# A change to a kernel

A Trainium2 kernel in Tile. Each change is traced through the code before it is run; then its result is given, and at the end why.

## The inputs

From the reference program:

~~~python
D_MODEL = 1024
BATCH = 1
SEQ = 256
DEPTH = 2
GRID_W = 64
CTX_LEN = 256
HEAD_DIM = 64
N_MIXERS = 4
GROUP_W = D_MODEL // N_MIXERS
HEADS = GROUP_W // HEAD_DIM
KV_HEADS_A = HEADS // 2
KV_HEADS_D = HEADS // 2
DIFF_DIM = HEAD_DIM // 2
WINDOW = 128
BLOCK_Q = 128
NA_ROWS = 8
NA_COLS = 16
ROPE_BASE = 10000.0
N_EXPERTS = 16
N_EXPERT_GROUPS = 4
EXPERTS_PER_GROUP = N_EXPERTS // N_EXPERT_GROUPS
TOP_K = 2
D_EXPERT = D_MODEL // 2
MOE_BLOCK = 256
ADA_CHUNKS = 6
EPS = 1e-6
NEG = -1e30
F32 = jnp.float32
COL_SIZES = (HEADS * HEAD_DIM, KV_HEADS_A * HEAD_DIM, KV_HEADS_A * HEAD_DIM,
             HEADS * HEAD_DIM, HEADS * HEAD_DIM, HEADS * HEAD_DIM,
             HEADS * 2 * DIFF_DIM, HEADS * 2 * DIFF_DIM, HEADS * HEAD_DIM,
             HEADS * HEAD_DIM, KV_HEADS_D * HEAD_DIM, KV_HEADS_D * HEAD_DIM)
D_IN = sum(COL_SIZES)
kernel_name = "hybrid_headgroup_diffusion_moe_trunk"
_drawn_inputs = setup_inputs
def setup_inputs(seed: int = 0) -> dict:
    key = jax.random.key(seed)
    ks = jax.random.split(key, 23)
    D = D_MODEL
    def nrm(k, shape, s):
        return jax.random.normal(k, shape, jnp.float32) * s
    def gain(k, shape):
        return 1.0 + 0.02 * jax.random.normal(k, shape, jnp.float32)
    return {
        "x": nrm(ks[0], (BATCH, SEQ, D), 1.0),
        "c": nrm(ks[1], (BATCH, D), 1.0),
        "ctx": nrm(ks[2], (BATCH, CTX_LEN, D), 1.0),
        "c_ctx": nrm(ks[3], (D,), 1.0),
        "ada_w": nrm(ks[4], (DEPTH, D, ADA_CHUNKS * D), 0.25 * D ** -0.5),
        "ada_b": nrm(ks[5], (DEPTH, ADA_CHUNKS * D), 0.02),
        "norm_mix_g": gain(ks[6], (DEPTH, D)),
        "norm_ffn_g": gain(ks[7], (DEPTH, D)),
        "w_in": nrm(ks[8], (DEPTH, D, D_IN), D ** -0.5),
        "qk_g_win": gain(ks[9], (DEPTH, 2, HEAD_DIM)),
        "qk_g_na": gain(ks[10], (DEPTH, 2, HEAD_DIM)),
        "qk_g_diff": gain(ks[11], (DEPTH, 2, DIFF_DIM)),
        "qk_g_gqa": gain(ks[12], (DEPTH, 2, HEAD_DIM)),
        "sink_win": nrm(ks[13], (DEPTH, HEADS), 0.5),
        "rpb_na": nrm(ks[14], (DEPTH, HEADS, 2 * NA_ROWS - 1, 2 * NA_COLS - 1), 0.1),
        "lambda_diff": nrm(ks[15], (DEPTH, 4, DIFF_DIM), 0.1),
        "out_gain": gain(ks[16], (DEPTH, D)),
        "w_out": nrm(ks[17], (DEPTH, D, D), D ** -0.5),
        "router_w": nrm(ks[18], (D, N_EXPERTS), D ** -0.5),
        "router_b": nrm(ks[19], (N_EXPERTS,), 0.01),
        "w_gate": nrm(ks[20], (DEPTH, N_EXPERTS, D, D_EXPERT), D ** -0.5),
        "w_up": nrm(ks[21], (DEPTH, N_EXPERTS, D, D_EXPERT), D ** -0.5),
        "w_down": nrm(ks[22], (DEPTH, N_EXPERTS, D_EXPERT, D), D_EXPERT ** -0.5),
    }
def setup_inputs(seed=0):
    import zlib
    import numpy as np
    out = dict(_drawn_inputs(seed))
    spreads = {}
    factors = {'norm_mix_g': 5.553,
     'norm_ffn_g': 3.436,
     'qk_g_win': 8.0,
     'qk_g_na': 8.0,
     'qk_g_diff': 8.0,
     'qk_g_gqa': 8.0,
     'sink_win': 8.0,
     'rpb_na': 6.792,
     'lambda_diff': 4.655,
     'out_gain': 8.0}
    for name, (base, spread) in spreads.items():
        noise = np.random.default_rng([zlib.crc32(name.encode()), seed]).standard_normal(out[name].shape)
        drawn = base * np.exp(spread * noise) if base else spread * noise
        out[name] = __import__('jax').numpy.asarray(drawn.astype(out[name].dtype))
    for name, factor in factors.items():
        out[name] = (out[name] * factor).astype(out[name].dtype)
    return out
~~~

## The kernel

This version passes the check below. Parts that the changes do not touch are left out, as marked.

~~~python
import math
from contextlib import ExitStack, nullcontext
import numpy as np
import concourse.bass as bass
import concourse.tile as tile
from concourse import mybir
from concourse.ap import dram_disjoint_views
from concourse.masks import make_identity
F32 = mybir.dt.float32
F32R = mybir.dt.float32r
F16 = mybir.dt.float16
BF16 = mybir.dt.bfloat16
I32 = mybir.dt.int32
AF = mybir.ActivationFunctionType
OP = mybir.AluOpType
AX = mybir.AxisListType
D = 1024
L = 2
SEQ = 256
CTX = 256
D_IN = 2560
NE = 16
FF = 512
EPS = 1e-6
NEG = -1e30
CAPS = (96, 64)
NA = 3
NC = (0, 5)
ND = 1
NB = ((4, 5, 7, 3, 6, 8, 2, 1, 0), (1, 3, 4, 0, 5, 2, 6, 7, 8))
PK = dict(c=(0, 16), nmg=(16, 16), og=(32, 16), rw=(48, 128), nfg=(176, 16), ab=(192, 16))
PKN = 208
RW = dict(g=(0, 2 * 448), sink=(896, 8), rb=(904, 16), lam=(920, 256))
RWN = 1176
CN = dict(rope=(0, 2 * 192), bm=(384, 64))
CNN = 448
GROUPS = ("C", "B", "A", "D")
CHUNKS = dict(A=("Aq", "Akv"), B=("Bq", "Bk", "Bv"), C=("Cq", "Ck", "Cv"), D=("Dq", "Dkv"))
ADAN = (0, 3, 5, 5, 4, 4, 5, 5, 4, 5)
CH = dict(Aq=0, Akv=256, Bq=512, Bk=768, Bv=1024, Cq=1280, Ck=1536, Cv=1792, Dq=2048, Dkv=2304)
YC = dict(A=0, B=2, C=4, D=6)
def body(tc, a, dbg=None):
    nc = tc.nc
    ctx = ExitStack()
    V, S, G, PE = nc.vector, nc.scalar, nc.gpsimd, nc.tensor
    def pool(name, bufs=1, space=None, stack=None, side=None):
        kw = {} if space is None else dict(space=space)
        if side is not None:
            kw["side"] = side
        return (stack or ctx).enter_context(tc.tile_pool(name=name, bufs=bufs, reuse_waits="tile", **kw))
# ... lines 51 to 53 left out
    ring_a = pool("ring")
    t4k = pool("t4k")
    ps = pool("ps", space=bass.MemoryType.PSUM)
    def psum(tag):
        return ps.tile([128, 512], F32, name=tag, bufs=dict(mm=2, ada=1, tr=2, S=2, o=1)[tag])
    def prefer(l, *by):
        return tc.high_priority(by[l])
    rots = dict()
    def psum_x(tag, l, n):
        if l == 0:
            return psum(tag)
        rots[tag] = rots.get(tag, 0) + 1
        return psum("ada" if rots[tag] % n == 0 else tag)
# ... lines 67 to 73 left out
    def add_ring(pl, tag, order):
        rings[tag] = pl
        for i in range(len(order)):
            pl.tile([128, 2048], F32, name=f"w{tag}{i}", bufs=1)
        slots_free.extend((tag, i) for i in order)
        pump()
    def add_tile(tag, t):
        fixed[tag, 0] = t
        slots_free.append((tag, 0))
        pump()
    def slot(x):
        return fixed[x] if x in fixed else rings[x[0]].tile([128, 2048], F32, name=f"w{x[0]}{x[1]}", bufs=1)
    def drop_ring(tag):
        assert all(x[0] != tag for x in used)
        slots_free[:] = [x for x in slots_free if x[0] != tag]
    def stream(out, in_):
        with tc.issue_after(state["dma"]) if state["dma"] is not None else nullcontext():
            state["dma"] = nc.sync.dma_start(out, in_).ins
# ... lines 92 to 104 left out
    def next_w(nm):
        if not issued:
            pump()
        n, tag, t = issued.pop(0)
        assert n == nm, (n, nm)
        used.append(tag)
        return t
    def done_w(n=1):
        for _ in range(n):
            slots_free.append(used.pop(0))
        pump()
    ada_q = []
    def jobs_ada(n):
        for _ in range(n):
            l, cg, k = ada_q.pop(0)
            jobs.append((f"ada{l}{cg}", 2048, a["ada_w"][l, 128 * k:128 * k + 128, 2048 * cg:2048 * cg + 2048]))
# ... lines 121 to 126 left out
    def job_in(l, nm):
        jobs.append((f"in{l}{nm}", 256, a["w_in"][l, :, CH[nm]:CH[nm] + 256]))
# ... lines 129 to 151 left out
    pk = const.tile([128, PKN], F32, name="pk")
    nc.scalar.dma_start(pk, a["pk"])
    tab = const.tile([128, 2048], F32, name="tab")
    rw, cn, tri = tab[:, 0:RWN], tab[:, RWN:RWN + CNN], tab[:, RWN + CNN:RWN + CNN + 256]
    def pkv(nm):
        o, n = PK[nm]
        return pk[:, o:o + n]
    def rwv(nm):
        o, n = RW[nm]
        return rw[:, o:o + n]
    scr2 = const.tile([128, 2, 8, 32], F32, name="sc")
    sc, rwp = scr2[:, 0], scr2[:, 1]
    V.memset(sc, 0.0)
    e1 = small.tile([128, 16], F32, name="c_e", bufs=1)
# ... lines 166 to 169 left out
    X = {}
    def load_X(p, src, ts, dma):
        xx = p.tile([128, len(ts), D], F32, name=f"x{ts[0]}")
        for i, t in enumerate(ts):
            X[t] = xx[:, i]
            dma(X[t], src[128 * t:128 * t + 128])
        return xx
    ident = const.tile([128, 128], F32, name="ident")
    make_identity(nc, ident)
    identr = const.tile([128, 128], F32R, name="identr")
    V.tensor_copy(identr, ident)
    sel4 = const.tile([128, 16], F32, name="sel4")
# ... lines 182 to 184 left out
    iot = const.tile([128, 128], F32, name="iot")
    G.iota(iot, pattern=[[1, 128]], base=0, channel_multiplier=0, allow_small_or_imprecise_dtypes=True)
    iot1 = const.tile([128, 128], F32, name="iot1")
    G.iota(iot1, pattern=[[1, 128]], base=1, channel_multiplier=0, allow_small_or_imprecise_dtypes=True)
    pcol = const.tile([128, 1], F32, name="pcol")
    G.iota(pcol, pattern=[[1, 1]], base=0, channel_multiplier=1, allow_small_or_imprecise_dtypes=True)
    mhalf = const.tile([128, 32], F32, name="mhalf")
    V.memset(mhalf, -0.5)
    def late_consts():
        C = {}
        C["upper"] = const.tile([128, 128], BF16, name="upper")
        V.tensor_scalar(C["upper"], iot, pcol, None, op0=OP.is_gt)
        C["ones_b"] = const.tile([128, 128], BF16, name="ones_b")
        V.memset(C["ones_b"], 1.0)
        C["ind2"] = const.tile([128, 2], F32, name="ind2")
# ... lines 200 to 202 left out
        C["sel"] = const.tile([128, 4, 128], F32, name="selm")
# ... lines 204 to 211 left out
        half = C["half"] = const.tile([128, 2], F32, name="half")
# ... lines 213 to 215 left out
        for nm, n, b in (("rep64", 64, 0), ("rep32", 32, 64)):
            C[nm] = const.tile([128, 128], F16, name=nm)
# ... lines 218 to 220 left out
        C["offs"] = const.tile([128, 2], F32, name="offs")
        V.memset(C["offs"][:, 0:1], 1024.0)
        V.memset(C["offs"][:, 1:2], 2048.0)
        C["tid"] = const.tile([128, 4, 2], F32, name="tid")
# ... lines 225 to 227 left out
        C["tok"] = const.tile([128, 2], F32, name="tok")
        for t in range(2):
            V.tensor_scalar(C["tok"][:, t:t + 1], pcol, 128.0 * t, None, op0=OP.add)
        C["tie"] = const.tile([128, 4, 4], F32, name="tie")
# ... lines 232 to 238 left out
    def rsqrt(out, x, d, c=1.0):
        V.tensor_scalar(x, x, 1.0 / (d * c * c), EPS / (c * c), op0=OP.mult, op1=OP.add)
        state["pow"] = G.tensor_tensor(out, x, mhalf[:x.shape[0], :x.shape[1]], op=OP.pow).ins
    modT = [const.tile([128, 2, 32], F32, name=f"modT{l}") for l in range(L)]
    amd = dram.tile([32, 512], F32, name="amd")
    acur = {}
    def ada_step(scr):
        l, cg, k = ada_run.pop(0)
        if k == 0:
            acur["p"] = psum("ada")
            ab = acur["b"] = scr.tile([128, 512], F32, name="abr")
# ... lines 250 to 272 left out
    def ada_block(j, scr):
# ... lines 274 to 281 left out
        ab = scr.tile([128, 512], F32, name="abk", bufs=2)
# ... lines 283 to 290 left out
    def mod_row(l, s, which):
        return ((l * 2 + (which - 2) // 2) * 2 + s) * 4 + 2 * (which % 2)
    def bcast(dst, l, s, which, dma=nc.scalar.dma_start):
        r0 = mod_row(l, s, which)
        dma(dst.rearrange("p (r n) -> p r n", r=2), amd[r0:r0 + 2].unsqueeze(0).to_broadcast([128, 2, 512]))
    T = {}
    lamt = const.tile([128, 4], F32, name="lamt")
    GA = dict(Aq=(0, 64), Ak=(64, 64), Dq=(128, 64), Dk=(192, 64), Cq=(256, 32), Ck=(288, 32), Bq=(320, 64), Bk=(384, 64))
    def gv(l, nm):
        o, n = GA[nm]
        return rw[:, 448 * l + o:448 * l + o + n]
# ... lines 302 to 316 left out
    def lambdas(l):
        lam_init = 0.8 - 0.6 * math.exp(-0.3 * l)
        lp = rwv("lam")[:, 128 * l:128 * l + 128].rearrange("p (a b n) -> p a b n", a=2, b=2)
        t = small.tile([128, 2, 32], F32, name="lm", bufs=1)
        V.tensor_mul(t, lp[:, :, 0], lp[:, :, 1])
        V.tensor_reduce(lamt[:, 0:2], t, axis=AX.X, op=OP.add)
        S.activation(lamt[:, 0:2], lamt[:, 0:2], AF.Exp)
        V.tensor_sub(lamt[:, 2:3], lamt[:, 0:1], lamt[:, 1:2])
        V.tensor_scalar(lamt[:, 3:4], lamt[:, 2:3], lam_init, -1.0, op0=OP.add, op1=OP.mult)
        return lam_init
    def stat(t, scr):
        ss = small.tile([128, 2], F32, name="ss")
        junk = scr.tile([128, 512], F32, name="z", bufs=2).bitcast(BF16)
        S.activation(junk, X[t], AF.Square, accum_out=ss[:, 0:1])
        rsqrt(ss[:, 1:2], ss[:, 0:1], D)
        return ss[:, 1:2]
    def make_hT(l, hTh, hTl, scr, ready):
        gs = small.tile([128, 2, 8], F32, name="gs", bufs=1)
        for s in range(2):
            xns = []
            for t in (2 * s, 2 * s + 1):
                ready(t)
                r = stat(t, scr)
                xn = scr.tile([128, D], F32, name="xn", bufs=4)
# ... lines 341 to 345 left out
            for kp in range(4):
                pt = psum("tr").rearrange("p (k t n) -> p k t n", k=2, t=2)
                f = scr.tile([128, 2, 256], F32, name="hfull", bufs=2)
# ... lines 349 to 359 left out
    SC = 0.125
    cnt = dict(ev=0, lo=0)
    def evac(out, in_, every=3):
        cnt["ev"] += 1
        if cnt["ev"] % every == 0:
            V.tensor_copy(out, in_)
        else:
            S.activation(out, in_, AF.Copy)
    def split_w(nm, pl, tag, bufs):
        w = next_w(nm)
        wp = []
        for q in range(4):
            x = pl.tile([128, 2, 2, 256], F32R, name=tag, bufs=bufs)
            r = w[:, 2 * q:2 * q + 2]
            S.activation(x[:, 0], r, AF.Copy)
            cnt["lo"] += 1
            (G if cnt["lo"] % 4 == 0 else V).tensor_sub(x[:, 1], r, x[:, 0].bitcast(F32))
            wp.append(x)
        done_w()
        return wp
    def products(acc, hT, wp, t, ks, first=True, last=True):
        hh, hl = hT
        c = slice(128 * t, 128 * t + 128)
        for k in ks:
            for i, (lh, rh) in enumerate(((hh, 0), (hl, 0), (hh, 1))):
                PE.matmul(acc, lhsT=lh[:, k, c], rhs=wp[k // 2][:, rh, k % 2], start=first and k == 0 and i == 0,
                          stop=last and k == 7 and i == 2)
    def begin(hT, scr, ws):
        hTh, hTl = hT
        gs = small.tile([128, 2, 8], F32, name="gs", bufs=1)
        xns = []
        def norm(t):
            r = stat(t, scr)
            xn = scr.tile([128, D], F32, name="xn", bufs=4)
            V.tensor_scalar(xn, X[t], r, None, op0=OP.mult)
            xns.append(xn)
# ... lines 396 to 399 left out
        for kp in range(4):
# ... lines 401 to 407 left out
            for s in range(2):
                pt = psum("tr").rearrange("p (k t n) -> p k t n", k=2, t=2)
                f = scr.tile([128, 2, 256], F32, name="hfull", bufs=2)
# ... lines 411 to 426 left out
    class Mixer:
        def __init__(self, l, need_ctx, lam_init):
            self.l, self.need_ctx, self.lam_init = l, need_ctx, lam_init
            self.Vt, self.q, self.k, self.yT = {}, {}, {}, {}
            self.nq = 512 if need_ctx else 256
            self.pending = []
# ... lines 433 to 451 left out
        def flush(self):
            while self.pending:
                self.pending.pop(0)()
        def heads(self, nm, g, nh, d, rope, isq, v=None):
            l, stg = self.l, self.stg
            tiles = list(range(4)) if (not isq or self.need_ctx) else [0, 1]
            W = nh * d
# ... lines 459 to 462 left out
            dst = [self.st.tile([128, 4, nq], F32R, name=tag, bufs=self.nst[tag]) for _ in range(units // 4)]
            def done(t, acc):
                u = stg.tile([128, 256], F32, name="u", bufs=6 if self.need_ctx else 4)[:, :W]
                S.activation(u, acc[:, :W], AF.Copy)
                sq = stg.tile([128, 256], F32, name="sq", bufs=2)[:, :W]
                S.activation(sq, acc[:, :W], AF.Square)
                ss = small.tile([128, 16], F32, name="hss", bufs=4)
# ... lines 470 to 474 left out
                with prefer(self.l, -150, -100):
                    u3 = u.rearrange("p (h d) -> p h d", d=d)
                    if rope and t < 2:
                        t2 = stg.tile([128, 256], F32, name="sq", bufs=2)[:, :W]
# ... lines 479 to 490 left out
                def later():
                    with prefer(self.l, -100, 0):
                        nb = units // 4
                        hb = nh // nb
                        for b in range(nb):
                            uh = u3[:, hb * b:hb * b + hb]
                            sk = stg.tile([128, 4, 128], F32R, name="sk", bufs=3)
# ... lines 498 to 520 left out
        def chunks(self, key):
# ... lines 522 to 525 left out
            v = self.st.tile([128, 4, 256], F32, name="v", bufs=2)
# ... lines 527 to 533 left out
        def scores(self, key, unit_q, units_k, t, k0):
            s = psum("S")
            n = len(units_k)
            for i, uk in enumerate(units_k):
                PE.matmul(s[:, k0:512], lhsT=self.q[key][unit_q // 4][:, unit_q % 4, 128 * t:128 * t + 128],
                          rhs=self.k[key][uk // 4][:, uk % 4, k0:512], start=i == 0, stop=i == n - 1)
            return s
        def put_PT(self, p, k0, PT, cols):
            n = (512 - k0) // 128
            pt = psum("tr").rearrange("p (q n) -> p q n", n=128)
            for i in range(n):
                PE.transpose(pt[:, i], p[:, k0 + 128 * i:k0 + 128 * i + 128], ident)
            evac(PT[:, 0:n, cols:cols + 128], pt[:, :n])
        def soft(self, s, t, k0, key, h, z, scale=-1.0):
            nm = small.tile([128, 4], F32, name="nm")
# ... lines 549 to 552 left out
            if key == "B" and lat:
                bb = self.sm.tile([128, 256], F32, name="bb", bufs=3 if self.need_ctx else 2)
# ... lines 555 to 568 left out
            p = self.sm.tile([128, 512], F32, name="p", bufs=4)
# ... lines 570 to 574 left out
        def attend(self, key, st):
# ... lines 576 to 581 left out
            Z = small.tile([128, 8], F32, name="Z", bufs=2)
            sq = self.sm.tile([128, 512], F32, name="sqo", bufs=1)
            oT = self.sm.tile([128, 512], F32, name="oT", bufs=1)
            for j in range(2):
                PTs = [self.sm.tile([128, 4, 256], F32, name="PT", bufs=self.nPT) for _ in range(2)]
                for tt in range(2):
                    for c in range(2):
# ... lines 589 to 595 left out
                        else:
                            cs = -(32 ** -0.5)
                            p = self.soft(self.scores(key, 2 * h, [2 * h], t, k0), t, k0, key, h, z, cs)
                            lr = small.tile([128, 2], F32, name="lr")
# ... lines 600 to 617 left out
            zr = small.tile([128, 8], F32, name="zr", bufs=2)
            V.reciprocal(zr, Z)
            n2 = small.tile([128, 8], F32, name="n2", bufs=2)
# ... lines 621 to 623 left out
            r = small.tile([128, 8], F32, name="go", bufs=2)
# ... lines 625 to 634 left out
            fs = small.tile([8, 128], F32, name="fs", bufs=2)
# ... lines 636 to 640 left out
            if key not in self.yT:
                n = 0 if self.need_ctx else GROUPS.index(key) % 2
                if n == 0:
                    self.yt = t4k.tile([128, 2, 2, 256], F32, name="t4k", bufs=4)
# ... lines 645 to 650 left out
        def out_pass(self, keys, w, ts, gate, scr, eng):
            for t in ts:
                for h in range(2):
# ... lines 654 to 658 left out
                    z = scr.tile([128, 512], F32, name="z", bufs=2)
# ... lines 660 to 663 left out
    h2d = [dram.tile([512 - 256 * l, D], F32, name=f"h2d{l}") for l in range(L)]
    yd = [dram.tile([1024 - 512 * l, D], F32, name=f"yd{l}") for l in range(L)]
    x1d = dram.tile([256, D], F32, name="x1d")
    EQ = (nc.gpsimd, nc.gpsimd)
    class Moe:
        def __init__(self, l, tiles, pers, scr):
            self.l, self.tiles, self.scr = l, tiles, scr
            nt = self.nt = len(tiles)
            CAP = self.CAP = CAPS[l]
            self.posm = pers.tile([128, nt, NE], F32, name="posm")
            self.mx = pers.tile([128, 2], F32, name="mx")
            self.mxi = pers.tile([1, 1], I32, name="mxi")
            self.persistent(pers)
            self.score = scr.tile([128, nt, 16], F32, name="score")
            ns = nt // 2
            self.gs = pers.tile([128, ns, 8], F32, name="gs")
            self.rwm, self.cb = [], scr.tile([128, ns, 16], F32, name="cb")
            for s in range(ns):
                V.scalar_tensor_tensor(self.gs[:, s], modT[l][:, s, 24:32], 1.0, pkv("nfg")[:, 8 * l:8 * l + 8],
                                       op0=OP.add, op1=OP.mult)
                rwm = scr.tile([128, 8, 32], F32, name=f"rwm{s}")
# ... lines 685 to 690 left out
                cc = scr.tile([16, 128], F32, name="cc")
# ... lines 692 to 695 left out
        def persistent(self, pers):
            nt, CAP = self.nt, self.CAP
            self.wts = pers.tile([128, nt, 2], F32, name="wts")
            self.idx_g = pers.tile([CAP, NE], I32, name="idxg")
            self.idx64 = pers.tile([128, NE], I32, name="idx64")
            self.idx32 = pers.tile([128, NE], I32, name="idx32") if CAP > 64 else None
            self.idv = pers.tile([128, nt, NE, 2], F16, name="idv")
            self.isl = pers.tile([128, 2, 2, NE], F32, name="isl")
# ... lines 704 to 706 left out
            nfg = scr.tile([128, D], F32, name="h2", bufs=3)
            nc.scalar.dma_start(nfg, bass.AP(tensor=a["norm_ffn_g"].tensor, offset=a["norm_ffn_g"].offset + l * D,
                                             ap=[[0, 128], [1, D]]))
            for s in range(2):
                gb = self.gb[s] = scr.tile([128, D], F32, name=f"gb{s}")
                sb = self.sb[s] = scr.tile([128, D], F32, name=f"sb{s}")
# ... lines 713 to 715 left out
        def keep(self, i, t, r):
            h2 = self.scr.tile([128, D], F32, name="h2", bufs=3)
            nc.scalar.activation(h2, X[t], AF.Copy, scale=r)
            G.tensor_tensor(h2, h2, self.gb[t // 2], op=OP.mult)
            G.tensor_tensor(h2, h2, self.sb[t // 2], op=OP.add)
            nc.sync.dma_start(h2d[self.l][128 * i:128 * i + 128], h2)
        def token_tile(self, t):
# ... lines 723 to 725 left out
            xT = scr.tile([128, 8, 128], F32, name="h2T", bufs=1)
# ... lines 727 to 736 left out
            lg = scr.tile([128, 128], F32, name="lg", bufs=2)
# ... lines 738 to 743 left out
        def route(self):
# ... lines 745 to 750 left out
            sel = scr.tile([128, nt, 16], F32, name="sel")
            V.tensor_add(sel, score, rwv("rb").unsqueeze(1).to_broadcast([128, nt, 16]))
            def rank(src, g, nm):
                d = scr.tile([128, 512], F32, name="z", bufs=2)[:, :nt * g * 16].rearrange("p (n i j) -> p n i j", i=4, j=4)
                V.tensor_sub(d, src.unsqueeze(2).to_broadcast([128, nt * g, 4, 4]),
                             src.unsqueeze(3).to_broadcast([128, nt * g, 4, 4]))
                V.tensor_tensor(d, d, C["tie"].unsqueeze(1).to_broadcast([128, nt * g, 4, 4]), op=OP.is_gt)
                rk = scr.tile([128, nt * g, 4], F32, name="r" + nm)
                V.tensor_reduce(rk, d, axis=AX.X, op=OP.add)
                return rk
# ... lines 761 to 763 left out
            gsc = scr.tile([128, nt * 4], F32, name="gsc")
# ... lines 765 to 768 left out
            Mb = scr.tile([128, nt, 16], BF16, name="Mb")
            M = scr.tile([128, nt, 16], F32, name="M")
            oh = scr.tile([128, 2, nt, 16], F32, name="oh")
# ... lines 772 to 787 left out
        def tables(self, oh, M, pp):
# ... lines 789 to 793 left out
            wv = scr.tile([128, 2, nt, 16], F32, name="wv")
            w2 = scr.tile([128, 2, nt], F32, name="w2")
            wsum = scr.tile([128, nt], F32, name="wsum")
            def rest():
                V.tensor_mul(wv, oh, score.unsqueeze(1).to_broadcast([128, 2, nt, 16]))
                V.tensor_reduce(w2, wv, axis=AX.X, op=OP.add)
                V.tensor_add(wsum, w2[:, 0], w2[:, 1])
                V.reciprocal(wsum, wsum)
                V.tensor_mul(self.wts.rearrange("p t k -> p k t"), w2, wsum.unsqueeze(1).to_broadcast([128, 2, nt]))
                V.tensor_reduce(self.mx[:, 0:1], pp[:, n16:n16 + 16], axis=AX.X, op=OP.max)
                V.tensor_copy(self.mxi, self.mx[0:1, 0:1])
            self.rest = rest
        def slot_batch(self, e0, n):
# ... lines 807 to 813 left out
            dd = scr.tile([128, 8], F16, name="dd", bufs=2)
# ... lines 815 to 824 left out
        def start(self):
            self.slot_batch(0, 2)
            self.gsl = []
            for i in range(2):
                gt = t4k.tile([128, D], F32, name="t4k", bufs=4)
                G.memset(gt, 0.0)
                self.gsl.append(gt)
                self.gather(gt[:self.CAP], self.idx_g[:, i:i + 1])
        def slots(self, n, pos_ap, idv_ap, p_i, scr):
            nt = self.nt
            for i in range(nt):
                o_ = scr.tile([128, 128], F16, name="ohs", bufs=4)
                V.tensor_scalar(o_[:, :n], iot1[:, :n], pos_ap(i), None, op0=OP.is_equal)
                PE.matmul(p_i, lhsT=o_[:, :n], rhs=idv_ap(i), start=i == 0, stop=i == nt - 1)
        def gather(self, gt, ix):
            G.indirect_dma_start(out=gt, out_offset=None, in_=h2d[self.l][:, :],
                                 in_offset=bass.IndirectOffsetOnAxis(ap=ix, axis=0),
                                 bounds_check=128 * self.nt - 1, oob_is_err=False)
        def scatter(self, ix, y, parts, view=None):
            yo, n = (yd[self.l] if view is None else self.ydv[view]), 256 * self.nt
            if view is not None and view >= 2 * NE - 2:
                yo, n = yo[:768], 768
            state["sc"] = G.indirect_dma_start(out=yo.rearrange("r (h n) -> (r h) n", h=parts),
                                 out_offset=bass.IndirectOffsetOnAxis(ap=ix, axis=0),
                                 in_=y, in_offset=None, bounds_check=n * parts - 1, oob_is_err=False).ins
        def to_xT(self, gt, n):
            xT = self.p2.tile([128, 8, 128], F32, name="xT", bufs=2)[:, :, :n]
            for hk in range(2):
                pt = psum("tr").rearrange("p (q n) -> p q n", n=128)
                for k in range(4):
                    PE.transpose(pt[:, k, :n], gt[:n, 512 * hk + 128 * k:512 * hk + 128 * k + 128], ident[:n, :n])
                evac(xT[:, 4 * hk:4 * hk + 4], pt[:, :, :n], every=2)
            return xT
        def tokens(self, e):
            xT = self.to_xT(self.gsl[e % 2], self.CAP)
            if e == 0:
                self.slot_batch(2, 2)
            if e + 2 < NE:
                self.gather(self.gsl[e % 2][:self.CAP], self.idx_g[:, e + 2:e + 3])
            return xT
        def first(self, e, between=None):
            l, CAP = self.l, self.CAP
            xT = self.xt.pop(e)
            pa = psum("mm")
            pb = psum(("ada", "o")[e % 2]) if CAP > 64 else None
            for hk in range(2):
                w = [next_w(f"e{l}"), next_w(f"e{l}")]
                for k in range(4):
                    for c in range(2):
                        PE.matmul(pa[64 * c:64 * c + 64], lhsT=xT[:, 4 * hk + k, 0:64], rhs=w[c][:, k],
                                  start=hk == 0 and k == 0, stop=hk == 1 and k == 3)
                if CAP > 64:
                    for k in range(4):
                        for c in range(4):
                            PE.matmul(pb[32 * c:32 * c + 32, 0:256], lhsT=xT[:, 4 * hk + k, 64:96],
                                      rhs=w[c // 2][:, k, 256 * (c % 2):256 * (c % 2) + 256],
                                      start=hk == 0 and k == 0, stop=hk == 1 and k == 3)
                done_w(2)
                if hk == 0 and between is not None:
                    between()
            return pa, pb
        def tk(self):
            t = t4k.tile([128, D], F32, name="t4k", bufs=4)
            self.sg2 = t[64:128, 0:256]
            return t[0:64, 0:512], t[0:64, 512:1024]
        def wide(self):
            t = t4k.tile([128, D], F32, name="t4k", bufs=4)
            return t[:, 0:512], t[:, 512:1024]
        def hidden(self, pa, pb):
            p2 = self.p2
            sg, h = self.tk()
            S.activation(sg, pa[0:64], AF.Silu)
            V.tensor_mul(h, sg, pa[64:128])
            pt = psum("tr").rearrange("p (q n) -> p q n", n=64)
            n = 4
            for k in range(4):
                PE.transpose(pt[:, k], h[:, 128 * k:128 * k + 128], ident[0:64, 0:64])
            if pb is not None:
                h2 = p2.tile([64, 256], F32, name="hh2", bufs=2)
                S.activation(self.sg2, pb[0:64, 0:256], AF.Silu)
                V.tensor_mul(h2, self.sg2, pb[64:128, 0:256])
                for k in range(2):
                    PE.transpose(pt[:, 4 + k], h2[:, 128 * k:128 * k + 128], ident[0:64, 0:64])
                n = 6
            hT = p2.tile([128, 8 if self.CAP > 64 else 4, 64], F32, name="hT", bufs=2 if self.CAP > 64 else 1)
            S.activation(hT[:, :n], pt[:, :n], AF.Copy)
            self.hT = hT
# ... lines 912 to 931 left out
        def gates(self, e):
            g = self.p2.tile([128, 768], F32, name="gsel", bufs=2)
            for i, h in ((0, slice(0, 512)), (1, slice(512, 768)))[:2 if self.CAP > 64 else 1]:
                S.activation(g[:, h], self.g5[1][:, h], AF.Copy, scale=self.isl[:, i, 1, e:e + 1])
                V.scalar_tensor_tensor(g[:, h], self.g5[0][:, h], self.isl[:, i, 0, e:e + 1], g[:, h],
                                       op0=OP.mult, op1=OP.add)
            return g
        def store(self, e, py, py2):
            p2 = self.p2
            g = self.gates(e)
            y = p2.tile([128, 512], F32, name="y", bufs=2)
            V.tensor_mul(y, py, g[:, 0:512])
            self.scatter(self.idx64[:, e:e + 1], y, 2, 2 * e)
            if py2 is not None:
                y2 = p2.tile([128, 256], F32, name="y2", bufs=2)
                state["y"] = V.tensor_mul(y2, py2[:, 0:256], g[:, 512:768]).ins
                self.scatter(self.idx32[:, e:e + 1], y2, 4, 2 * e + 1)
        def experts(self, p2):
            self.p2, self.xt = p2, {}
            self.start()
            self.fetch(0)
            p = self.first(0, lambda: self.fetch(1))
            for e in range(NE):
                if e % 4 == 0 and e + 4 < NE:
                    self.slot_batch(e + 4, 4)
                q = self.next(e, p)
                self.second(e)
                if e == NE - 1:
                    self.early = {t: t4k.tile([128, D], F32, name="t4k", bufs=4) for t in range(2)}
                    for t in range(2):
                        with tc.issue_after(state["sc"]):
                            EQ[t].dma_start(self.early[t], self.rows(t, 0))
                p = q
        def fetch(self, e):
            if e < NE:
                self.xt[e] = self.tokens(e)
        def next(self, e, p):
            def between():
                self.hidden(*p)
                self.fetch(e + 2)
            if e + 1 < NE:
                return self.first(e + 1, between)
            self.hidden(*p)
        def overflow(self):
            l, nt, CAP, p2 = self.l, self.nt, self.CAP, self.p2
            state["dma"] = None
            v = nc.values_load(self.mxi[:1, :1], min_val=0, max_val=512)
            with tc.If(v > CAP):
                ecol = p2.tile([128, 1], F32, name="ecol")
                V.memset(ecol, 0.0)
                with tc.For_i(0, NE, 1) as ei:
                    eq = p2.tile([128, 16], F32, name="eq")
                    V.tensor_scalar(eq, iot[:, 0:16], ecol, None, op0=OP.is_equal)
                    V.tensor_scalar(ecol, ecol, 1.0, None, op0=OP.add)
                    pe_ = p2.tile([128, nt, 16], F32, name="pe_")
                    eqb = eq.unsqueeze(1).to_broadcast([128, nt, 16])
                    V.tensor_mul(pe_, self.posm, eqb)
                    pos = p2.tile([128, nt], F32, name="pos")
                    V.tensor_reduce(pos, pe_, axis=AX.X, op=OP.add)
                    idc = p2.tile([128, nt, 2], F16, name="idc")
                    for k in range(2):
                        V.tensor_mul(pe_, self.idv[:, :, :, k], eqb)
                        idf = p2.tile([128, nt], F32, name="idf")
                        V.tensor_reduce(idf, pe_, axis=AX.X, op=OP.add)
                        V.tensor_copy(idc[:, :, k], idf)
                    for b in range(-(-(128 * nt - CAP) // 128)):
                        posb = p2.tile([128, nt], F32, name="posb")
                        V.tensor_scalar(posb, pos, -float(CAP + 128 * b), None, op0=OP.add)
                        pi = psum("o")
                        self.slots(128, lambda i: posb[:, i:i + 1], lambda i: idc[:, i], pi[:, 0:2], p2)
                        ix = p2.tile([128, 2], I32, name="ix")
                        V.tensor_add(ix, pi[:, 0:2], C["offs"])
                        self.gather(self.gsl[0], ix[:, 0:1])
                        y = self.general(ei, self.to_xT(self.gsl[0], 128))
                        for c in range(2):
                            h = slice(512 * c, 512 * c + 512)
                            z = p2.tile([128, 512], F32, name="y", bufs=2)
                            for s, op in enumerate((OP.is_ge, OP.is_lt)):
                                ms = p2.tile([128, 1], F32, name="ms")
                                V.tensor_scalar(ms, ix[:, 1:2], 512.0, None, op0=op)
                                g = p2.tile([128, 512], F32, name="wk", bufs=2)
                                r = mod_row(l, s, 5) + c
                                nc.sync.dma_start(g, amd[r:r + 1].to_broadcast([128, 512]))
                                if s:
                                    V.scalar_tensor_tensor(z, g, ms, z, op0=OP.mult, op1=OP.add)
                                else:
                                    V.tensor_scalar(z, g, ms, None, op0=OP.mult)
                            V.tensor_mul(y[:, h], y[:, h], z)
                        self.scatter(ix[:, 1:2], y, 1)
        def general(self, ei, xT):
            l, p2 = self.l, self.p2
            pgs = []
            for nm in ("w_gate", "w_up"):
                pg = psum("mm")
                for k in range(8):
                    wk = p2.tile([128, 1, 512], F32, name="wk", bufs=2)
                    nc.sync.dma_start(wk, a[nm][l, bass.ds(ei, 1), 128 * k:128 * k + 128].rearrange("e p n -> p e n"))
                    PE.matmul(pg, lhsT=xT[:, k], rhs=wk[:, 0], start=k == 0, stop=k == 7)
                pgs.append(pg)
            sg, h = self.wide()
            S.activation(sg, pgs[0], AF.Silu)
            V.tensor_mul(h, sg, pgs[1])
            pt = psum("tr").rearrange("p (q n) -> p q n", n=128)
            for k in range(4):
                PE.transpose(pt[:, k], h[:, 128 * k:128 * k + 128], ident)
            hT = p2.tile([128, 4, 128], F32, name="hT", bufs=2)
            S.activation(hT, pt, AF.Copy)
            y = p2.tile([128, D], F32, name="yo")
            for hf in range(2):
                py = psum("S")
                for f in range(4):
                    wk = p2.tile([128, 1, 512], F32, name="wk", bufs=2)
                    nc.sync.dma_start(wk, a["w_down"][l, bass.ds(ei, 1), 128 * f:128 * f + 128,
                                                      512 * hf:512 * hf + 512].rearrange("e p n -> p e n"))
                    PE.matmul(py, lhsT=hT[:, f], rhs=wk[:, 0], start=f == 0, stop=f == 3)
                V.tensor_copy(y[:, 512 * hf:512 * hf + 512], py)
            return y
        def rows(self, t, k):
            r = 512 * (1 - t // 2) + 256 * (1 - k) + 128 * (t % 2)
            return yd[self.l][r:r + 128]
        def combine(self, t, scr):
# ... lines 1053 to 1055 left out
            for k in range(2):
                if k not in yy:
                    yy[k] = scr.tile([128, D], F32, name="yy", bufs=6)
# ... lines 1059 to 1064 left out
    class MoeOnChip(Moe):
        def persistent(self, pers):
            self.tw = pers.tile([128, self.nt, NE, 2], F32, name="tw")
            self.ms = pers.tile([128, self.nt, NE], F32, name="ms")
            self.cnt = pers.tile([128, NE], F32, name="cnt")
            self.wsum = pers.tile([128, self.nt], F32, name="wsum")
            self.h2s = {}
        def keep(self, i, t, r):
            hi, lo = self.h2s[i] = [t4k.tile([128, D], F32R, name="t4k", bufs=4) for _ in range(2)]
            S.activation(hi, X[t], AF.Copy, scale=r)
            if i == 0:
                V.scalar_tensor_tensor(lo, X[t], r, hi.bitcast(F32), op0=OP.mult, op1=OP.subtract)
                return
            for c in range(2):
                h = slice(512 * c, 512 * c + 512)
                z = self.scr.tile([128, 512], F32, name="zn", bufs=2)
                G.tensor_scalar(z, X[t][:, h], r, None, op0=OP.mult)
                G.tensor_sub(lo[:, h], z, hi[:, h].bitcast(F32))
        def modulated(self, xT, px, d):
            sc, sh = self.gs[:, 0, d:d + 1], modT[self.l][:, 0, 16 + d:17 + d]
            if d % 2:
                V.tensor_scalar(xT, px, sc, sh, op0=OP.mult, op1=OP.add)
            else:
                S.activation(xT, px, AF.Identity, bias=sh, scale=sc)
# ... lines 1089 to 1096 left out
            def rest():
                V.tensor_reduce(wsum, ms, axis=AX.X, op=OP.add)
                V.reciprocal(wsum, wsum)
                V.tensor_mul(tw[:, :, :, 1], ms, wsum.unsqueeze(2).to_broadcast([128, nt, 16]))
                V.tensor_reduce(self.mx[:, 0:1], self.cnt, axis=AX.X, op=OP.max)
                V.tensor_copy(self.mxi, self.mx[0:1, 0:1])
            self.rest = rest
        def batch(self, e0):
            p2, nt, n = self.p2, self.nt, 4
            OH = []
            for t in range(nt):
                o = p2.tile([128, n, 2, 64], F32R, name=f"OH{t}")
# ... lines 1109 to 1112 left out
            xT = p2.tile([128, 8, 64 * n], F32, name="xTb")
# ... lines 1114 to 1126 left out
        def weights(self, e0):
            p2, nt, n, OH = self.p2, self.nt, 4, self.OH
            pw = psum("S")
            for e in range(n):
                for t in range(nt):
                    PE.matmul(pw[:, 8 * e:8 * e + 2], lhsT=OH[t][:, e].rearrange("p c x -> p (c x)").bitcast(F32),
                              rhs=self.tw[:, t, e0 + e], start=t == 0, stop=t == nt - 1)
            sw = p2.tile([128, n, 3], F32, name="sw", bufs=2)
            V.tensor_copy(sw[:, :, 0:2], pw[:, 0:8 * n].rearrange("p (e x) -> p e x", x=8)[:, :, 0:2])
            V.tensor_scalar(sw[:, :, 2:3], sw[:, :, 0:1], -128.0, None, op0=OP.add)
            for e in range(n):
                self.sw[e0 + e] = sw[:, e]
        def fetch(self, e):
            pass
        def tk(self):
            return self.sgh[64:128], self.sgh[0:64]
        def wide(self):
            t = self.p2.tile([128, D], F32, name="sgh")
            return t[:, 0:512], t[:, 512:1024]
        def store(self, e, py, py2):
            p2, nt = self.p2, self.nt
            sw = self.sw[e]
            oT = p2.tile([128, nt, 128], F32R, name="oTb")
# ... lines 1150 to 1152 left out
            ys = p2.tile([128, 2, 512], F32R, name="ys")
# ... lines 1154 to 1158 left out
            def add():
                for t in range(nt):
                    for c in range(2):
                        PE.matmul(self.acc[t, c], lhsT=oT[:, t], rhs=ys[:, c], start=False, stop=e == NE - 1)
            self.todo.append(add)
        def experts(self, p2):
            self.p2, self.xt = p2, {}
            self.sw, self.todo = {}, []
            self.sgh, self.y = scr2.rearrange("p a k n -> p (a k n)"), C["sel"].rearrange("p a n -> p (a n)")
            self.batch(0)
            p = self.first(0)
            tags = ["ada", "o", "S", "tr"]
            self.acc = {(t, c): psum(tags[2 * t + c]) for t in range(2) for c in range(2)}
            with tc.issue_after(self.last):
                for (t, c), acc in self.acc.items():
                    PE.matmul(acc, lhsT=ident, rhs=X[t][:, 512 * c:512 * c + 512], start=True, stop=False)
            self.rest()
            self.weights(0)
            add_tile("x", xx.rearrange("p t n -> p (t n)"))
            for e in range(NE):
                q = self.next(e, p)
                if e % 4 == 2 and e + 2 < NE:
                    self.batch(e + 2)
                while self.todo and q:
                    self.todo.pop(0)()
                self.second(e)
                if e % 4 == 2 and e + 2 < NE:
                    self.weights(e + 2)
                p = q
            while self.todo:
                self.todo.pop(0)()
        def finish(self, p2):
            self.p2 = p2
            x = slot([y for y in slots_free if y[0] == "a"][0])
            for t in range(self.nt):
                X[t] = x[:, D * t:D * t + D]
                for c in range(2):
# ... lines 1196 to 1198 left out
                    else:
                        S.activation(X[t][:, h], self.acc[t, c], AF.Copy)
            self.overflow()
            for t in range(self.nt):
                (nc.sync, nc.scalar)[t].dma_start(a["out"][128 * t:128 * t + 128], X[t])
        def overflow(self):
            nt, CAP, p2 = self.nt, self.CAP, self.p2
            state["dma"] = None
            v = nc.values_load(self.mxi[:1, :1], min_val=0, max_val=512)
            with tc.If(v > CAP):
                ecol = p2.tile([128, 1], F32, name="ecol")
                V.memset(ecol, 0.0)
                with tc.For_i(0, NE, 1) as ei:
                    eq = p2.tile([128, 16], F32, name="eq")
                    V.tensor_scalar(eq, iot[:, 0:16], ecol, None, op0=OP.is_equal)
                    V.tensor_scalar(ecol, ecol, 1.0, None, op0=OP.add)
                    eqb = eq.unsqueeze(1).to_broadcast([128, nt, 16])
                    pe_ = p2.tile([128, nt, 16], F32, name="pe_")
                    pos = p2.tile([128, nt, 2], F32, name="pos")
                    for k, src in enumerate((self.posm, self.tw[:, :, :, 1])):
                        V.tensor_mul(pe_, src, eqb)
                        V.tensor_reduce(pos[:, :, k], pe_, axis=AX.X, op=OP.add)
                    for b in range(-(-(128 * nt - CAP) // 128)):
                        posb = p2.tile([128, nt], F32, name="posb")
                        V.tensor_scalar(posb, pos[:, :, 0], -float(CAP + 128 * b), None, op0=OP.add)
                        OH = []
                        for t in range(nt):
                            o = p2.tile([128, 128], F32, name=f"OH{t}")
                            V.tensor_scalar(o, iot1, posb[:, t:t + 1], None, op0=OP.is_equal)
                            OH.append(o)
                        xT = p2.tile([128, 8, 128], F32, name="xTb")
                        for d in range(8):
                            px = psum("mm")[:, 0:128]
                            for i in range(2 * nt):
                                PE.matmul(px, lhsT=self.h2s[i % nt][i // nt][:, 128 * d:128 * d + 128].bitcast(F32),
                                          rhs=OH[i % nt], start=i == 0, stop=i == 2 * nt - 1)
                            self.modulated(xT[:, d], px, d)
                        y = self.general(ei, xT)
                        for t in range(nt):
                            V.tensor_scalar(OH[t], OH[t], pos[:, t, 1:2], None, op0=OP.mult)
                            pt = psum("mm")[:, 0:128]
                            PE.transpose(pt, OH[t], ident)
                            ot = p2.tile([128, 128], F32, name="oTb", bufs=2)
                            V.tensor_copy(ot, pt)
                            for c in range(2):
                                h = slice(512 * c, 512 * c + 512)
                                pz = psum("mm")
                                PE.matmul(pz, lhsT=ot, rhs=y[:, h], start=True, stop=True)
                                z = p2.tile([128, 512], F32, name="y", bufs=2)
                                g = p2.tile([128, 512], F32, name="y", bufs=2)
                                r = mod_row(self.l, 0, 5) + c
                                nc.sync.dma_start(g, amd[r:r + 1].to_broadcast([128, 512]))
                                V.tensor_mul(z, pz, g)
                                V.tensor_add(X[t][:, h], X[t][:, h], z)
# ... lines 1253 to 1255 left out
    C = {}
    for l in range(L):
        need_ctx = l < L - 1
        tiles = list(range(4)) if need_ctx else [0, 1]
        P, Q = sides[l], sides[1 - l]
        stP, stQ = ExitStack(), ExitStack()
        T["ropes"] = pool(f"rt{l}", stack=stP, side=P).tile([128, 2, 2, 320], F32, name="ropes")
        ap_ = pool(f"ada{l}", stack=stP, side=P)
        hp = pool(f"hT{l}", stack=stP, side=P)
        hT = [hp.tile([128, 8, 512], F32R, name=f"hT{i}") for i in range(2)]
        ws = pool(f"ws{l}", stack=stP, side=P)
        stg = pool(f"stg{l}", stack=stP, side=P)
        with ExitStack() as st4:
# ... lines 1269 to 1273 left out
            else:
                make_hT(l, *hT, hs, lambda t: moe.combine(t, fin))
        if l == 0:
            C.update(late_consts())
# ... lines 1278 to 1307 left out
        for s in range(len(tiles) // 2):
            gate[s] = scr.tile([128, D], F32, name=f"gate{s}") if need_ctx else t4k.tile([128, D], F32, name="t4k", bufs=4)
            bcast(gate[s], l, s, 2, dma)
        add_ring(ring_c, "c", range(NC[l]))
        moe = (Moe if l < L - 1 else MoeOnChip)(l, tiles, pers, scr)
        for st in range(2 if need_ctx else 1):
            m.attend(g, st)
# ... lines 1315 to 1318 left out
        for _ in m.out_pass(GROUPS[:-1], w, tiles, gate, scr, G):
# ... lines 1320 to 1322 left out
        for t in m.out_pass((g,), w, tiles, gate, scr, V):
            moe.token_tile(t)
        done_w()
        moe.route()
        if l < L - 1:
            moe.rest()
        stR.close()
        if l == L - 1:
            add_tile("t", tab)
        stM = ExitStack()
        p2 = pool(f"moe{l}", stack=stM, side=P)
        if l < L - 1:
            moe.g5 = {}
            for s in range(len(tiles) // 2):
                g = moe.g5[s] = p2.tile([128, 768], F32, name=f"g5{s}")
                r = mod_row(l, s, 5)
                for c in range(4):
                    if c < 2:
                        nc.sync.dma_start(g[64 * c:64 * c + 64, 0:512], amd[r + c:r + c + 1].to_broadcast([64, 512]))
                    nc.sync.dma_start(g[32 * c:32 * c + 32, 512:768],
                                        amd[r + c // 2:r + c // 2 + 1, 256 * (c % 2):256 * (c % 2) + 256].to_broadcast([32, 256]))
        else:
            moe.gate = p2.tile([128, 512], F32, name="gh")
            for c in range(2):
                r = mod_row(l, 0, 5) + c
                nc.scalar.dma_start(moe.gate[64 * c:64 * c + 64], amd[r:r + 1].to_broadcast([64, 512]))
        with ExitStack() as stE:
            moe.experts(pool(f"moee{l}", stack=stE, side=P))
            if l < L - 1:
                moe.overflow()
        drop_ring("c")
        drop_ring("b")
        stB.close()
        if l == L - 1:
            moe.finish(pool("ov", side=Q))
        if l < L - 1:
            fin = pool(f"fin{l}", stack=stM, side=P)
    stM.close()
    stX.close()
    ctx.close()
def _rope_tables():
    p = np.arange(256)
    row, col = (p // 64).astype(np.float32), (p % 64).astype(np.float32)
    def table(h):
        half = h // 2
        inv = (np.float32(10000.0) ** (-np.arange(half, dtype=np.float32) / np.float32(half))).astype(np.float32)
        cs, sn = [], []
        for pos in (row, col):
            ang = (pos[:, None] * inv).astype(np.float32).astype(np.float64)
            c, s = np.cos(ang), np.sin(ang)
            cs += [c, c]
            sn += [-s, s]
        return np.concatenate(cs + sn, axis=1).astype(np.float32)
    t64, t32 = table(32), table(16)
    return np.concatenate([t64, t32], axis=1)
def _constants():
    cn = np.zeros((128, CNN), np.float32)
    r = _rope_tables()
    cn[:, 0:192], cn[:, 192:384] = r[:128], r[128:]
    qc = np.arange(128) % 64
    cs = np.clip(qc - 8, 0, 48)
    kc = np.arange(64)
    ok = (kc[None] >= cs[:, None]) & (kc[None] < cs[:, None] + 16)
    cn[:, 384:448] = np.where(ok, 0.0, 1e30)
    return cn
# ... lines 1388 to 1392 left out
    def put(nm, v):
        pk[:, PK[nm][0]:PK[nm][0] + v.shape[1]] = v
# ... lines 1395 to 1428 left out
def _perm():
    idx = []
    for c in range(8):
        base = (c // 2) * 256
        j = c % 2
        for p in range(128):
            hh, d = p // 64, p % 64
            h = 2 * hh + j if c // 2 in (0, 3) else 2 * j + hh
            idx.append(base + 64 * h + d)
    return np.array(idx)
_NAMES = ["xc", "pk", "rows", "cn", "rpbt", "ada_w", "ada_b", "w_in", "w_out", "norm_ffn_g", "w_gate", "w_up", "w_down"]
def kernel(**inputs):
# ... lines 1441 to 1446 left out
    for name in _NAMES:
        arr = lay[name]
        arrays[f"in_{name}_dram"] = arr
        args[name] = nc.dram_tensor(f"in_{name}_dram", arr.shape, mybir.dt.from_np(arr.dtype), kind="ExternalInput").ap()
    args["out"] = nc.dram_tensor("out_0_dram", (SEQ, D), F32, kind="ExternalOutput").ap()
# ... lines 1452 to 1456 left out
~~~

## The check

Each version is built for the chip and then run in the instruction-level simulator with its race detector on. The run must end, and the outputs must be finite and agree with the reference within bounds. A version can fail by a data race, a semaphore race, a deadlock, NaN or inf, wrong values, a read of memory that it has not written, or a refusal by the build. The simulator fills memory that was never written with NaN and refuses most reads of bytes that still belong to an earlier tile. Tile gives a tile its slot at its first write; tiles of one tag take their slots in the order in which the code first writes them, while other ready work may be reordered; a deadlock over slots is found when the kernel is built.

## Change 1, to the kernel above

~~~diff
--- before.py
+++ after.py
@@ -949,6 +949,7 @@
         def experts(self, p2):
             self.p2, self.xt = p2, {}
             self.start()
+            self.overflow()
             self.fetch(0)
             p = self.first(0, lambda: self.fetch(1))
             for e in range(NE):
@@ -1001,8 +1002,10 @@
                         self.slots(128, lambda i: posb[:, i:i + 1], lambda i: idc[:, i], pi[:, 0:2], p2)
                         ix = p2.tile([128, 2], I32, name="ix")
                         V.tensor_add(ix, pi[:, 0:2], C["offs"])
-                        self.gather(self.gsl[0], ix[:, 0:1])
-                        y = self.general(ei, self.to_xT(self.gsl[0], 128))
+                        gt = t4k.tile([128, D], F32, name="t4k", bufs=4)
+                        G.memset(gt, 0.0)
+                        self.gather(gt, ix[:, 0:1])
+                        y = self.general(ei, self.to_xT(gt, 128))
                         for c in range(2):
                             h = slice(512 * c, 512 * c + 512)
                             z = p2.tile([128, 512], F32, name="y", bufs=2)
@@ -1348,8 +1351,6 @@
                 nc.scalar.dma_start(moe.gate[64 * c:64 * c + 64], amd[r:r + 1].to_broadcast([64, 512]))
         with ExitStack() as stE:
             moe.experts(pool(f"moee{l}", stack=stE, side=P))
-            if l < L - 1:
-                moe.overflow()
         drop_ring("c")
         drop_ring("b")
         stB.close()
~~~

### Trace

1. The diff by hunk.
 - Hunk 1: `Moe.experts` gains `self.overflow()` between `self.start()` and `self.fetch(0)`. It now runs before the expert loop of layer 0, in the `moee0` pool `p2`, with PSUM tags `o`, `tr`, `mm`, `S`.
 - Hunk 2: inside the `For_i` body, `self.gsl[0]` gives way to a new `gt`, tag `t4k` (bufs=4, `[128, 1024]` F32), with a memset, a gather and `to_xT(gt, 128)`.
 - Hunk 3: the call of `moe.overflow()` after `experts` is removed. `MoeOnChip` has its own `experts`, `overflow` and `finish`, so layer 1 keeps its code.

2. Operands at the new place. `self.mxi` is written by `rest()`, called after `moe.route()` when `l < L - 1`, before `experts`. `self.posm` and `self.idv` belong to routing: `slot_batch(0, 2)` in `start()` already needs them, although the writers are left out. `C["offs"]`, `iot`, `iot1` and `amd` are written earlier. `self.p2` is set two lines above. Every read has an earlier writer as far as the printed lines show.

3. `state["dma"] = None` in `overflow` now happens before the loop. What does that reset do? `stream` adds an ordering edge from the previous weight DMA. With None, the next `stream` issues without an edge across the `If`, then chains on. In the passing code the same reset preceded later weight streaming for layer 1. Data dependencies on weight tiles stay tracked by Tile; only a NoSync order is lost.

4. Slots of tag `t4k`, four of them. `start()` takes two: `gsl[0]`, `gsl[1]`, each written by `G.memset` and a gather. They are live until `tokens(14)` and `tokens(15)`. In layer 0 `yT` also used `t4k` tiles, read in `out_pass`, which is finished before. Inside `overflow`, per iteration of `b`, `gt` takes a third, and `general` takes `wide()` as the fourth. Capacity is 512−96=416, so `-(-416 // 128)` gives 4 values of b: tiles gt0, wide0, gt1, wide1 and so on.

5. Does the rotation deadlock? gt0 is released after `to_xT`, whose PE transposes do not depend on any later t4k tile. wide0 is released after the `h` transposes. If slots are handed out by release rather than fixed rotation, gt1 takes gt0's slot, wide1 takes wide0's. If rotation is strict, gt1 would need gsl[0]'s slot, whose last read is `to_xT` in `tokens(14)`, issued after the `If`. That would be a cycle. The language text describes "allocate slots from free pool", so a free slot, not a rotation, is chosen. In the passing expert loop, the same situation stands: gsl[0] and gsl[1] remain live while `tk()` takes t4k tiles for experts 0 to 13, with only two free slots. The allocation therefore comes from the free set, and the cycle does not form.

6. Tiles live across the `If`: gsl[0], gsl[1] are held through it, untouched. The `idx_g` columns 0 and 1 were consumed by the gathers. `slot_batch(0, 2)` may hold only its own temporaries.

7. PSUM tags at this place. `pi = psum("o")`, one slot; `mm` two; `S` two; `tr` two. No expert accumulation is open, since `first(0)` comes later. `slot_batch` and `token_tile` banks have been read by then. `general` allocates two `mm` tiles, both read before the next b. Nothing is held.

8. Other tags shared with the loop: `y` bufs=2, `hT` bufs=2, `xT` bufs=2, `ohs` bufs=4. `hT` in `general` is `[128, 4, 128]`, 512 elements, against `[128, 8, 64]`, 512 elements. `y` is `[128, 512]` in both. The order of use is reversed, with equal sizes, so no space grows: gt is in the existing `t4k`.

9. Scatter order into `yd`. Overflow entries have positions above CAP, so their rows are disjoint from those of experts. Before, the scatter in `overflow` followed the experts' scatters; now it precedes them. `scatter(ix, y, 1)` uses `yd[self.l]` whole, while experts use `self.ydv[view]`, disjoint views (by import `dram_disjoint_views`). Does `rows` reading still see it? At `e == NE - 1` the early reads come after `state["sc"]`, on `yd` itself. Reads of `yd` depend on the writers of `yd`, in order; the overflow scatter is earlier still.

10. Does a view carry the earlier write to `yd`? Rows differ, so no byte clash matters.

11. What did the early DMA do before? `early` held two t4k tiles read before `overflow` in the old code, when the overflow branch ran after them; that would have missed overflow rows. The move cures that, a plausible aim.

12. New access: `G.memset(gt, 0.0)` then an indirect DMA on the same queue, tracked by Tile as WAW. gt is fully written, so out-of-range rows read 0. `to_xT(gt, 128)` reads `gt[:128]`, legal. `ident[:128, :128]` is legal.

13. Does the `If` run? Layer 0 has 512 tokens with top 2 of 16, a mean of 64 per expert and CAP 96, so the branch may be taken or not. Either way instructions are as above. Prefetched weight DMAs pending from `pump` occupy the Sync queue ahead of the `If`; each waits only for slots already released through `done_w`, since a stream is issued by program order.

14. Weighing: the riskiest new access is the `t4k` allocation of `gt` and `wide()` with both gsl tiles live; step 5 closes it with the free-pool allocation that `tk()` already needs. The removed call left no wait behind that the readers of `yd` rely on. A pass is forecast, with leftover risk in slots inside the loop and in the left-out `slot_batch`.

Verdict before the run: it passes the check (chance of passing: 72 in 100).

### Result

The version deadlocked.

~~~text
DeadlockException: Deadlock detected!
Tile wb5_5421 (needed by I-5422, InstDMACopy from kernel.py::91) is waiting for a slot of tag 'wb5' (without tag= or offset=, a tile's tag is its name) of pool 'ringb0' (bufs=1); all of that tag's slots are held by wb5_4265.
Tile t4k_4755 (needed by I-4707, BassTileConditionalBlock from kernel.py::980) is waiting for a slot of tag 't4k' (without tag= or offset=, a tile's tag is its name) of pool 't4k' (bufs=4); only 2 of that tag's slots are held (by t4k_4683, t4k_4688), but this control-flow block can't start until as many are free as its body uses.
If the tiles on a line above must be live at the same time, raise bufs= for their tag or give some of them another tag.
  line 1453, in kernel: with _tile.TileContext(nc) as tc:
~~~

## Trying a fix

The second line of the message names the fault: the conditional block I-4707 cannot start, because two slots of `t4k` are held by t4k_4683 and t4k_4688 and its body uses more than the two left. Those two are likely the `gsl` tiles, first written in `start()`, whose last reads in `tokens(14)` and `tokens(15)` follow the block. The body writes `gt` and `wide()` in each of four rounds. Placing `self.overflow()` after `self.start()` sets this off. The wb5_5421 line likely follows from it, since wb5_4265 awaits an expert's read. All four slots must be free at the block. The new body no longer uses `gsl`, so running it before `start()` supplies them without extra space.

~~~diff
--- before.py
+++ after.py
@@ -949,6 +949,6 @@
         def experts(self, p2):
             self.p2, self.xt = p2, {}
+            self.overflow()
             self.start()
-            self.overflow()
             self.fetch(0)
             p = self.first(0, lambda: self.fetch(1))
~~~

The message shows only two holders of `t4k`, and both are now written after the block, so all `bufs=4` slots can be free for its body; `start()` takes its pair after the block releases them. No pool grows. The remaining risks are a left-out line of `slot_batch` that writes something the overflow reads, and the reversed order of the scatter into whole `yd` and those through `ydv`, which the deadlock may have hidden. A pass is more likely than not. Chance of passing: 72 in 100.

The patched version passed the check.

The run confirms that no block now waits for `t4k` while the `gsl` pair is held; the patched version was not run on a chip. This cures the fault and keeps the change. It gives up having expert 0's and 1's gathers under way before the block. "All four slots must be free at the block" is not shown: the message implies only more than two. That `slot_batch` writes nothing the overflow needs was a guess resting on left-out lines. The run does not show whether `v > CAP` held, so it may not have tested the values that the block's body produces.

## Why change 1 failed

An `If` is scheduled as one unit, and by the message it starts only when as many slots of a tag are free as its body uses. Tiles first written before it whose last reads cannot be scheduled ahead of it can free none. Before the change the call followed the expert loop: `gsl[1]` had had its last read, and the body reused `gsl[0]` and took only the `wide()` tiles from the tag, one after another. The two `early` tiles were first written before that block as well, but their reads in `combine` do not depend on it and can be scheduled ahead of it.

On a chip. The build stops while the instructions are being ordered, so no program exists and nothing reaches a chip.

The trace in hindsight. Step 5 failed. It settled the cycle with "a free slot, not a rotation, is chosen", taking as proof that `tk()` lives on two slots in the expert loop. That loop is straight Python code, where each tile waits on its own; `gt` and `wide()` sit inside `tc.If` and `tc.For_i`, where the whole block must be granted its slots before it starts. Step 4 had the needed facts: two tiles held across the block, and a body opening more tiles of the same four-slot tag. Step 14 repeats the error when it says that "step 5 closes it".

Step 13 speaks of weight DMAs ahead of the `If`, and the message does not contradict it: I-5422 is numbered after the block, I-4707. What it left out is the weight DMAs behind the block: `done_w` only records a slot as reusable in the Python trace, and such a DMA still waits for the matmuls that read the slot.

Step 11's point, that `early` reads `yd` before the old overflow scatter, was not tested by these runs. The patched version does not have that order, since its overflow precedes the experts.

To carry over. When a conditional block moves to where tiles of a tag are still live, or gains tiles of that tag, compare the slots its whole body may use with those left free, since tiles whose last read cannot be scheduled ahead of the block cannot release theirs.
